# A change to a kernel

A Trainium2 kernel in raw Bass. Each change is traced through the code before it is run; then its result is given, and at the end why.

## The inputs

From the reference program:

~~~python
D_MODEL = 1024
BATCH = 1
SEQ = 256
DEPTH = 1
DEC_BATCH = 8
DEC_SEQ = 8
PAST_LEN = 2048
PAGE_SIZE = 128
LRU_WIDTH = D_MODEL
LRU_HEADS = 16
LRU_BLOCK = LRU_WIDTH // LRU_HEADS
LRU_C = 8.0
CONV_A_WIDTH = 4
SC_WIDTH = D_MODEL
CONV_B_WIDTH = 3
IN_WIDTH = 2 * LRU_WIDTH + 3 * SC_WIDTH + 2 * D_MODEL
N_EXPERTS = 32
TOP_K = 4
D_FF = D_MODEL
SWIGLU_LIMIT = 7.0
SWIGLU_ALPHA = 1.702
MOE_BLOCK = 128
LN_EPS = 1e-5
DEEPNORM_ALPHA = (2.0 * DEPTH) ** 0.25
DEEPNORM_BETA = (8.0 * DEPTH) ** -0.25
kernel_name = "hawk_shortconv_moe_deepnorm_step"
_drawn_inputs = setup_inputs
def setup_inputs(seed: int = 0) -> dict:
    key = jax.random.key(seed)
    ks = jax.random.split(key, 26)
    nrm = lambda k, shape, scale: scale * jax.random.normal(k, shape, jnp.float32)
    u = jax.random.uniform(ks[9], (DEPTH, LRU_WIDTH), jnp.float32, 0.9, 0.999)
    a0 = u ** (1.0 / LRU_C)
    lru_lambda = jnp.log(a0) - jnp.log1p(-a0)
    return {
        "x_prompt": nrm(ks[0], (BATCH, SEQ, D_MODEL), 1.0),
        "x_sample": nrm(ks[1], (DEC_BATCH, DEC_SEQ, D_MODEL), 1.0),
        "state_rglru_h": nrm(ks[2], (DEPTH, DEC_BATCH, LRU_WIDTH), 0.5),
        "state_rglru_conv": nrm(ks[3], (DEPTH, DEC_BATCH, CONV_A_WIDTH - 1, LRU_WIDTH), 1.0),
        "state_shortconv": nrm(ks[4], (DEPTH, DEC_BATCH, CONV_B_WIDTH - 1, SC_WIDTH), 1.0),
        "w_in": nrm(ks[5], (DEPTH, D_MODEL, IN_WIDTH), D_MODEL ** -0.5),
        "b_in": nrm(ks[6], (DEPTH, IN_WIDTH), 0.02),
        "conv_a_w": nrm(ks[7], (DEPTH, CONV_A_WIDTH, LRU_WIDTH), CONV_A_WIDTH ** -0.5),
        "conv_a_b": nrm(ks[8], (DEPTH, LRU_WIDTH), 0.02),
        "lru_wa": nrm(ks[10], (DEPTH, LRU_HEADS, LRU_BLOCK, LRU_BLOCK), LRU_BLOCK ** -0.5),
        "lru_ba": nrm(ks[11], (DEPTH, LRU_WIDTH), 0.02),
        "lru_wx": nrm(ks[12], (DEPTH, LRU_HEADS, LRU_BLOCK, LRU_BLOCK), LRU_BLOCK ** -0.5),
        "lru_bx": nrm(ks[13], (DEPTH, LRU_WIDTH), 0.02),
        "lru_lambda": lru_lambda,
        "conv_b_w": nrm(ks[14], (DEPTH, CONV_B_WIDTH, SC_WIDTH), CONV_B_WIDTH ** -0.5),
        "w_out": nrm(ks[15], (DEPTH, D_MODEL, D_MODEL), DEEPNORM_BETA * D_MODEL ** -0.5),
        "ln1_g": 1.0 + nrm(ks[16], (DEPTH, D_MODEL), 0.02),
        "ln1_b": nrm(ks[17], (DEPTH, D_MODEL), 0.02),
        "router_w": nrm(ks[18], (DEPTH, D_MODEL, N_EXPERTS), D_MODEL ** -0.5),
        "router_b": nrm(ks[19], (DEPTH, N_EXPERTS), 0.01),
        "w_gu": nrm(ks[20], (DEPTH, N_EXPERTS, D_MODEL, 2 * D_FF), D_MODEL ** -0.5),
        "b_gu": nrm(ks[21], (DEPTH, N_EXPERTS, 2 * D_FF), 0.02),
        "w_down": nrm(ks[22], (DEPTH, N_EXPERTS, D_FF, D_MODEL), DEEPNORM_BETA * D_FF ** -0.5),
        "b_down": nrm(ks[23], (DEPTH, N_EXPERTS, D_MODEL), 0.02),
        "ln2_g": 1.0 + nrm(ks[24], (DEPTH, D_MODEL), 0.02),
        "ln2_b": nrm(ks[25], (DEPTH, D_MODEL), 0.02),
    }
def setup_inputs(seed=0):
    import zlib
    import numpy as np
    out = dict(_drawn_inputs(seed))
    spreads = {}
    factors = {'lru_ba': 8.0,
     'lru_bx': 7.129,
     'router_b': 3.084,
     'b_gu': 8.0,
     'b_down': 6.379,
     'ln2_g': 2.85,
     'ln2_b': 2.807}
    for name, (base, spread) in spreads.items():
        noise = np.random.default_rng([zlib.crc32(name.encode()), seed]).standard_normal(out[name].shape)
        drawn = base * np.exp(spread * noise) if base else spread * noise
        out[name] = __import__('jax').numpy.asarray(drawn.astype(out[name].dtype))
    for name, factor in factors.items():
        out[name] = (out[name] * factor).astype(out[name].dtype)
    return out
~~~

## The kernel

This version passes the check below. Parts that the changes do not touch are left out, as marked.

~~~python
from contextlib import ExitStack
import concourse.bass as bass
from concourse import mybir
P = 128
D = 1024
KC = D // P
SEQ, DB, DS = 256, 8, 8
NS = DB * DS
T = SEQ + NS
TILES = [(0, P), (P, P), (2 * P, NS)]
IN_W = 7 * D
NP = 7 * KC
RING = 4
SLOTS, UNITS = 11, 6
HALVED = (0, 1, 2, 4, 10)
SLOT_OF = (2, 0, 1, 4, 3, 5, 6, 7, 8, 9, 10)
FREED, SPLIT = SLOTS, SLOTS + 4
WIDE = 4 * D
LOOP = 14
ALONE = (0, LOOP, LOOP + 2)
AHEAD, FIRST_X = 3, 3
NE, TOPK, FF = 32, 4, 1024
ROWS = 64
MAX_EXTRA = T * TOPK // ROWS
NB = (T + ROWS - 1) // ROWS
HALF = 512
ALPHA = 2.0 ** 0.25
EPS = 1e-5
LIMIT, SW_ALPHA = 7.0, 1.702
XA, GA, BG, CG, V, MA, MB = range(7)
ORDER = [XA, CG, V, GA, BG, MA, MB]
CAW, CAB, LBA, LBX, LAM, CBW, BIN = 0, 32, 40, 48, 56, 64, 88
NPRM = BIN + 7 * KC
ALU = mybir.AluOpType
ACT = mybir.ActivationFunctionType
AX_X = mybir.AxisListType.X
# ... lines 37 to 41 left out
XB, TB, CB = 2, 3, (4, 6, 4)
NEXT_LAST = ((1, 6), (0, 4), (2, 2))
LAST_SUMS = ((1, 6), (0, 4), (2, 0))
T_ORDER = (2, 0, 1)
XT_BANK = {2: 5, 0: 0, 1: 2}
LG_BANK = {2: 4, 0: 5, 1: 0}
PREV, LIST = LOOP - 1, 24
LOWEST, HIGHEST = -3.0e38, 3.0e38
class Chain:
    def __init__(self, eng, sem):
        self.eng, self.sem, self.n, self.off = eng, sem, 0, 0
    def __call__(self, ins):
        ins.then_inc(self.sem, 1)
        self.n += 1
        self.eng.wait_ge(self.sem, self.off + self.n)
def hybrid_layer(nc, x_prompt, x_sample, state_h, state_conv, state_sc, w_in, b_in, conv_a_w,
# ... lines 58 to 62 left out
    with ctx:
        def sb(name, shape, dt=F32):
            return ctx.enter_context(nc.sbuf_tensor(name, shape, dt))
        def sem(name):
            return ctx.enter_context(nc.semaphore(name))
        base = -(-nc.sbuf_base // 32) * 32
        size = (nc.sbuf_usable_end - base) // 32 * 32
        ctx.enter_context(nc.sbuf_tensor("arena", [P, size // 4], F32))
        slot = 4 * WIDE
        XT, X1 = SLOTS * slot, SLOTS * slot + 12 * D
        MID = X1 + 12 * D
        MID_SIZE = 10 * D
        at = [MID + MID_SIZE]
        def place(name, shape, offset, dt=F32):
            return nc.alloc_sbuf_tensor_at(name, shape, dt, offset=base + offset)
        def small_tile(name, shape, dt=F32):
            n = 4
            for d in shape[1:]:
                n *= d
            at[0] += -(-n // 32) * 32
            assert at[0] <= size, at[0] - size
            return place(name, shape, at[0] - -(-n // 32) * 32, dt)
        ring = place("ring", [P, 2 * SLOTS, WIDE // 2], 0)
        raw = place("raw", [P, RING, KC, P], 8 * slot)
        w_hi = place("w_hi", [P, RING, KC, P], 9 * slot, F32R)
        w_lo = place("w_lo", [P, RING, KC, P], 4 * slot, F32R)
        dsm = place("dsm", [P, 2 * D], 7 * slot + 8 * D)
        bias_raw = place("bias_raw", [P, 3 * HALF], 2 * slot)[:, :]
        dat = [0]
        def in_dsm(n):
            dat[0] += n
            assert dat[0] <= 2 * D
            return dsm[:, dat[0] - n:dat[0]]
# ... lines 96 to 108 left out
        st_rows = x1[:, 2, :]
        x_hi = place("x_hi", [P, KC, T], 6 * slot, F32R)
        x_lo = place("x_lo", [P, KC, T], 6 * slot + 10 * D, F32R)
        ln_b = place("ln_b", [P, D], 7 * slot)[:, :]
        ln_g = place("ln_g", [P, D], 7 * slot + 4 * D)[:, :]
# ... lines 114 to 140 left out
        PS = ctx.enter_context(nc.psum_tensor("PS", [P, 8, HALF], F32))
# ... lines 142 to 148 left out
        def halves(ap):
            return ap.rearrange("p (a n) -> p a n", a=2)
        def pr(t):
            return t[:, 0:SEQ]
        def sm(t):
            return t[:, SEQ:T].rearrange("p (b s) -> p b s", b=DB)
# ... lines 155 to 157 left out
        def y_rows(a, low):
            first = ROWS * (a ^ low)
            return ys[first:first + ROWS, a, :]
# ... lines 161 to 169 left out
        def route(n):
            rat[0] += n
            assert rat[0] <= D
            return x_tok[:, 2, rat[0] - n:rat[0]]
# ... lines 174 to 187 left out
        prm_in, st_in, wab_in, misc_in, ln_in = (sem(n) for n in
                                                 ("prm_in", "st_in", "wab_in", "misc_in", "ln_in"))
        raw_in = [sem(f"raw_in{j}") for j in range(RING)]
        hi_ok, lo_ok = sem("hi_ok"), sem("lo_ok")
        wout_in = [sem(f"wout_in{j}") for j in range(4)]
        bias_in, bias_hi, bias_ok = sem("bias_in"), sem("bias_hi"), sem("bias_ok")
# ... lines 194 to 198 left out
        x_turned, prm_turned, st_turned = sem("x_turned"), sem("prm_turned"), sem("st_turned")
        proj_done, proj_taken = sem("proj_done"), sem("proj_taken")
        gates_done, gates_taken = sem("gates_done"), sem("gates_taken")
        wcur_ok = sem("wcur_ok")
        prm_ok = sem("prm_ok")
        xa_free, cv_free, xc_ok, block_ok = sem("xa_free"), sem("cv_free"), sem("xc_ok"), sem("block_ok")
        t_ok, sq_ok = sem("t_ok"), sem("sq_ok")
        xlo_ok = sem("xlo_ok")
        wout_done, shifted = sem("wout_done"), sem("shifted")
        mixhi_ok, mixlo_ok, outhi_ok, outlo_ok = (sem(n) for n in ("mixhi_ok", "mixlo_ok", "outhi_ok", "outlo_ok"))
# ... lines 209 to 231 left out
        def out_rows(j):
            return ring[:, (4, 7, 16, 17)[j], :].rearrange("p (k n) -> p k n", k=2)
        HALF_K = KC // 2
        out_hi = place("out_hi", [P, HALF_K, D], 4 * slot, F32R)
        out_lo2 = [place(f"out_lo{j}", [P, 2, D], (2 * slot, 3 * slot + slot // 2)[j], F32R) for j in range(2)]
        def out_lo(k):
            return out_lo2[k // 2][:, k % 2, :]
        def half_of(n, h):
            if n == 0:
                return ring[:, 5 + h, :]
            if n == 4 and h == 0:
                return x_tok[:, 0:2, :].rearrange("p a n -> p (a n)")
            return ring[:, 2 * SLOT_OF[n % SLOTS] + h, :]
        def rows_at(n):
            return [half_of(n, k // 2)[:, k % 2 * D:(k % 2 + 1) * D] for k in range(4)]
        mix_s = place("mix_s", [P, 2, 2, HALF_K, P], X1, F32R)
        def mix_of(t):
            return mixT[:, 0:HALF_K, t * P:(t + 1) * P]
# ... lines 250 to 252 left out
        def placed(n):
            e, u = n // UNITS, n % UNITS
            if e < NE - 2:
                return e, u
            n -= UNITS * (NE - 2)
            return (NE - 2 + n // 4, n % 4) if n < 8 else (NE - 2 + (n - 8) // 2, 4 + n % 2)
        def landed(n, it):
            twice = 2 if (n - UNITS * LOOP) % SLOTS < 2 * UNITS - SLOTS else 1
            return it * (16 * twice) + 16 * (n // SLOTS + 1 + (n % SLOTS in HALVED))
        def rows_in(i):
            return i + 1 if i < LOOP + 2 else i + 2
        @block.sync
        def _(sp):
            def load_piece(q):
                if q >= RING:
                    sp.wait_ge(lo_ok, q - RING + 1)
                col = ORDER[q % 7] * D + (q // 7) * P
                sp.dma_start(raw[:, q % RING], win_v[:, :, col:col + P]).then_inc(raw_in[q % RING], 16)
            def rows_of_unit(n, e):
                first, u = placed(n)
                e = ds(first if e is None else e, 1)
                if u < 4:
                    return 2, w_gu[0, e, 2 * u * P:2 * (u + 1) * P, :].rearrange("a (p j) n -> p (a j) n", j=2)
                u -= 4
                return 4, w_down[0, e, 4 * u * P:4 * (u + 1) * P, :].rearrange("a (p j) n -> p (a j) n", j=4)
            def load_unit(n, e=None):
                k, src = rows_of_unit(n, e)
                h = 2 * SLOT_OF[n % SLOTS]
                sp.dma_start(ring[:, h:h + 2, :].rearrange("p h (j n) -> p (h j) n", j=k // 2), src)\
                  .then_inc(unit_in[n % SLOTS], 16)
            def load_half(n, j):
                k, src = rows_of_unit(n, None)
                k //= 2
                return sp.dma_start(half_of(n, j).rearrange("p (j n) -> p j n", j=k), src[:, j * k:(j + 1) * k, :])
# ... lines 287 to 291 left out
            for src, n in ((conv_a_w, 32), (conv_a_b, 8), (lru_ba, 8), (lru_bx, 8), (lru_lambda, 8), (conv_b_w, 24)):
                v = src[0] if n > 8 else src
                sp.dma_start(vrows[rows:rows + n, 0, :], v.rearrange("a (c p) -> (a c) p", p=P)).then_inc(prm_in, 16)
                rows += n
# ... lines 296 to 301 left out
            sp.wait_ge(zero_ok, 1)
            for a, w in enumerate((lru_wa, lru_wx)):
                for j in range(2):
                    sp.dma_start(wab[64 * j:64 * j + 64, a, :, 64 * j:64 * j + 64],
# ... lines 306 to 315 left out
            def load_out(j):
                sp.dma_start(out_rows(j), wout_v[:, 2 * j:2 * j + 2, :]).then_inc(wout_in[j], 16)
            for q in range(7, NP):
                load_piece(q)
                if q % 4 == 3 and 7 <= q < 7 + 4 * (KC + 2):
                    k = (q - 7) // 4
                    if k == 6:
# ... lines 323 to 325 left out
                    elif k < KC:
                        load_out(k - 6)
                    else:
                        load_half(10, k - KC).then_inc(unit_in[10], 16)
            sp.dma_start(rw[:, :, :], router_w[0].rearrange("(k p) e -> p k e", p=P)).then_inc(misc_in, 16)
            sp.dma_start(rb[:, 0:NE], router_b[0:1, :].to_broadcast([P, NE])).then_inc(misc_in, 16)
            sp.dma_start(ln_g, ln1_g[0:1, :].to_broadcast([P, D])).then_inc(ln_in, 16)
            for j in range(2, 4):
                sp.wait_ge(lo_ok, NP - 6 + 2 * j)
                load_out(j)
            sp.wait_ge(proj_done, NP)
            sp.dma_start(ln_b, ln1_b[0:1, :].to_broadcast([P, D])).then_inc(ln_in, 16)
            load_unit(6)
# ... lines 339 to 352 left out
            for n in range(SLOTS, UNITS * (LOOP + 2)):
# ... lines 354 to 357 left out
                elif n == SPLIT:
                    load_half(n, 1).then_inc(unit_in[4], 16)
                else:
                    load_unit(n)
            sp.wait_ge(items_ok, 1)
            n_loop = sp.value_load(pairs[0:1, 0:1], min_val=1, max_val=1 + MAX_EXTRA // 2)
            n_more = sp.value_load(pairs[0:1, 1:2], min_val=0, max_val=MAX_EXTRA // 2)
            with sp.If(n_loop > 1):
                with sp.Fori(1, n_loop) as it:
                    for s in range(2):
                        e = sp.value_load(items[0:1, 0, ds(2 * it + (s + 1), 1)], min_val=0, max_val=NE - 1)
                        for u in range(UNITS):
                            j = UNITS * s + u
                            before = (j - SLOTS if j >= SLOTS else
                                      j - 2 * UNITS if j >= 2 * UNITS - SLOTS else j + SLOTS - 2 * UNITS)
                            sp.wait_ge(used, it * (2 * UNITS) + (UNITS * LOOP + before + 1))
                            load_unit(UNITS * LOOP + j, e)
            for n in range(UNITS * (LOOP + 2), UNITS * NE - 2):
                sp.wait_ge(used, n_more * (2 * UNITS) + (n - SLOTS + 1))
                load_unit(n)
            for n in range(UNITS * NE - 2, UNITS * NE):
                sp.wait_ge(used, n_more * (2 * UNITS) + (n - SLOTS + 1))
                for h in range(2):
                    load_half(n, h).then_inc(last_in[n % 2 * 2 + h], 16)
            sp.wait_ge(used, n_more * (2 * UNITS) + (UNITS * NE - SLOTS + 1))
            sp.dma_start(ln2g, ln2_g[0:1, :].to_broadcast([P, D])).then_inc(ln2_in, 16)
            sp.dma_start(ln2b, ln2_b[0:1, :].to_broadcast([P, D])).then_inc(ln2_in, 16)
            for q, (t, _) in enumerate(LAST_SUMS):
                t0, n = TILES[t]
                sp.wait_ge(out_ok, q + 1)
                dst = y_prompt[0, t0:t0 + n, :] if t < 2 else y_sample.rearrange("b s d -> (b s) d")
                sp.dma_start(dst, x1[0:n, t, :]).then_inc(out_sem, 16)
            sp.wait_ge(out_sem, 48)
        @block.gpsimd
        def _(pool):
            pool.memset(ident[:, :], 0.0).then_inc(pool_own, 1)
            pool.memset(upper[:, :], 1.0).then_inc(pool_own, 1)
            pool.memset(ones[:, :], 1.0).then_inc(const_ok, 1)
            pool.wait_ge(pool_own, 2)
            pool.affine_select(out=ident[:, :], in_=ident[:, :], compare_op=ALU.not_equal, fill=1.0,
                               base=0, pattern=[[-1, P]], channel_multiplier=1).then_inc(const_ok, 1)
            pool.affine_select(out=upper[:, :], in_=upper[:, :], compare_op=ALU.is_gt, fill=0.0,
                               base=0, pattern=[[1, P]], channel_multiplier=-1).then_inc(const_ok, 1)
            pool.memset(wab, 0.0).then_inc(zero_ok, 1)
            pool.memset(rb[:, NE:], 0.0).then_inc(pad_ok, 1)
            pool.iota(iota, pattern=[[1, ROWS]], base=1, channel_multiplier=0,
                      allow_small_or_imprecise_dtypes=True).then_inc(const_ok, 1)
            pool.iota(row_no[:, :], pattern=[[0, 1]], base=0, channel_multiplier=1,
                      allow_small_or_imprecise_dtypes=True).then_inc(const_ok, 1)
        @block.scalar
        def _(act):
            def split_high(q):
                act.wait_ge(raw_in[q % RING], 16 * (q // RING + 1))
                if q >= RING:
                    act.wait_ge(proj_done, q - RING + 1)
                act.activation(w_hi[:, q % RING], raw[:, q % RING], ACT.Copy).then_inc(hi_ok, 1)
            act.dma_start(x_tok[0:NS, 2, :], x_sample.rearrange("b s d -> (b s) d")).then_inc(x_in[2], 16)
            for k in range(KC):
                if k == FIRST_X:
                    split_high(0)
                act.wait_ge(x_turned, k + 1)
                act.activation(x_hi[:, k, :], PS[:, k, 0:T], ACT.Copy).then_inc(proj_taken, 1)
            for q in range(1, AHEAD):
                split_high(q)
            act.wait_ge(prm_turned, 1)
            act.activation(prm, PS[:, 6, 0:NPRM], ACT.Copy).then_inc(gates_taken, 1)
            act.wait_ge(st_turned, 1)
            act.activation(stT, PS[:, 7, 0:KC * 48].rearrange("p (k r) -> p k r", k=KC), ACT.Copy)\
               .then_inc(gates_taken, 1)
            split_high(AHEAD)
            act.wait_ge(prm_ok, 1)
            act.activation(spt[:, 0, :], spt[:, 1, :], ACT.Exp, scale=-1.0).then_inc(prm_ok, 1)
            for q in range(NP):
                c, j = q // 7, q % 7
                m = ORDER[j]
                bias = prm[:, BIN + m * KC + c:BIN + m * KC + c + 1]
                if 0 < q < NP - AHEAD:
                    split_high(q + AHEAD)
                if q == 5:
                    act.wait_ge(prm_ok, 3)
                if q == 8:
                    act.wait_ge(bias_in, 128)
                    act.activation(bias4[:, :, :].rearrange("p b n -> p (b n)"), bias_raw, ACT.Copy)\
                       .then_inc(bias_hi, 1)
                act.wait_ge(proj_done, q + 1)
                ps = PS[:, j % 6, 0:T]
                if m == XA:
                    act.wait_ge(xa_free, c + 1)
                    act.activation(xa_p[:, 3:259], pr(ps), ACT.Identity, bias=bias)
                    act.activation(xa_s[:, :, 3:11], sm(ps), ACT.Identity, bias=bias).then_inc(proj_taken, 1)
                elif m in (CG, V, BG):
                    if m == CG:
                        act.wait_ge(block_ok, c + 1)
                    act.activation({CG: cgt, V: vt, BG: bgt}[m], ps, ACT.Identity, bias=bias).then_inc(proj_taken, 1)
                elif m == GA:
                    act.activation(gel, ps, ACT.Gelu_apprx_tanh, bias=bias).then_inc(proj_taken, 1)
                else:
                    dst, o = (tma, c) if m == MA else (tmb, KC + c)
                    act.activation(dst, ps, ACT.Tanh, bias=bhalf[:, o:o + 1], scale=0.5).then_inc(proj_taken, 1)
                if j == 6:
                    act.wait_ge(gates_done, 2 * c + 2)
                    act.activation(ti, PS[:, 7, 0:T], ACT.Tanh, bias=ghalf[:, KC + c:KC + c + 1], scale=0.5)\
                       .then_inc(gates_taken, 1)
                    act.activation(tr, PS[:, 6, 0:T], ACT.Tanh, bias=ghalf[:, c:c + 1], scale=0.5)\
                       .then_inc(gates_taken, 1)
                    act.wait_ge(gates_taken, 2 * c + 4)
                    act.activation(tr, tr, ACT.Tanh, bias=sp2[:, c:c + 1], scale=sp2[:, c:c + 1]).then_inc(t_ok, 1)
                    act.wait_ge(t_ok, c + 1)
                    act.activation(sq, tr, ACT.Sqrt).then_inc(sq_ok, 1)
            def turned(q):
                t0, n = TILES[T_ORDER[q]]
                act.wait_ge(x1_turned, q + 1)
                b = XT_BANK[T_ORDER[q]]
                if n == P:
                    src = PS[:, b:b + 2, :].rearrange("p a (k m) -> p (a k) m", m=P)
                else:
                    src = PS[:, b, :].rearrange("p (k m) -> p k m", m=n)
                act.activation(xT[:, :, t0:t0 + n], src, ACT.Copy).then_inc(x1T_ok, 1)
            act.wait_ge(wcur_ok, KC)
            act.wait_ge(block_ok, HALF_K + 1)
            for t in range(2):
                act.activation(mix_s[:, t, 0], mix_of(t), ACT.Copy).then_inc(mixhi_ok, 1)
            act.wait_ge(proj_done, NP)
            for k in range(HALF_K):
                act.wait_ge(wout_in[k // 2], 16)
                act.activation(out_hi[:, k, :], out_rows(k // 2)[:, k % 2, :], ACT.Copy).then_inc(outhi_ok, 1)
            act.wait_ge(wout_done, 1)
            act.activation(x1[0:NS, 2, HALF:D], PS[64:64 + NS, 4, :], ACT.Copy).then_inc(shifted, 1)
            for q, t in enumerate(T_ORDER):
                n = TILES[t][1]
                act.wait_ge(var_ok, q + 1)
                act.activation(mv[0:n, t, 3:4], mv[0:n, t, 2:3], ACT.Sqrt).then_inc(std_ok, 1)
                if q == 1:
                    turned(0)
            turned(1)
            t0, n = TILES[T_ORDER[2]]
            for h in range(2):
                act.wait_ge(x1_turned, 3 + h)
                act.activation(xT[:, 4 * h:4 * h + 4, t0:t0 + n],
                               PS[:, XT_BANK[T_ORDER[2]] + h, :].rearrange("p (k m) -> p k m", m=n), ACT.Copy)\
                   .then_inc(x1T_ok, 1)
            act.wait_ge(so_turned, 1)
            act.activation(so_rows.rearrange("r (a n) -> r a n", a=2), PS[0:54, 6:8, :], ACT.Copy)\
               .then_inc(so_ok, 1)
            act.wait_ge(top_ok, 3)
            act.activation(ek, ek, ACT.Exp).then_inc(exp_ok, 1)
            def take_xg(count):
                act.wait_ge(xg_done, count)
                act.activation(xg_sb, PS[:, XB, :], ACT.Copy).then_inc(xg_ok, 1)
            def take_xgT(count):
                act.wait_ge(tx_done, count)
                act.activation(xgT_f, PS[:, TB, :], ACT.Copy).then_inc(xgT_ok, 1)
            take_xg(1)
            take_xgT(1)
            act.wait_ge(pos_turned, 1)
            act.activation(posT4[:, :], PS[:, 6, 0:T], ACT.Copy).then_inc(posT_ok, 1)
            act.wait_ge(so_ok, 1)
            row = 0
            for dst, n in ((h_prompt[0], 1), (h_sample[0], 8), (conv_prompt[0, 0], 3),
                           (conv_sample[0].rearrange("b j d -> (b j) d"), 24), (sc_prompt[0, 0], 2),
                           (sc_sample[0].rearrange("b j d -> (b j) d"), 16)):
                act.dma_start(dst, so_rows[row:row + n, :]).then_inc(so_out, 16)
                row += n
            def one_expert(i, it):
                act.wait_ge(gm_ok, 2 * it + (i + 1))
                act.activation(th, gm, ACT.Tanh, scale=SW_ALPHA / 2).then_inc(th_ok, 1)
                if i + 1 < NE:
                    take_xg(2 * it + (rows_in(i) + 1))
                act.wait_ge(ht_done, 2 * it + (i + 1))
                act.activation(hT_f, PS[:, TB, :], ACT.Copy, scale=0.5).then_inc(hT_ok, 1)
                if i + 1 < NE:
                    take_xgT(2 * it + (rows_in(i) + 1))
                act.wait_ge(used, 2 * UNITS * it + UNITS * (i + 1))
                for a in range(2):
                    act.activation(y_rows(a, 0), PS[64 * a:64 * a + 64, XB, :], ACT.Copy).then_inc(yhi_ok, 1)
# ... lines 533 to 544 left out
            i, twice = NE - 1, 2 * n_more
            act.wait_ge(gm_ok, twice + i)
            act.activation(th, gm, ACT.Tanh, scale=SW_ALPHA / 2).then_inc(th_ok, 1)
            take_xg(twice + rows_in(i))
            act.wait_ge(ht_done, twice + i)
            act.activation(hT_f, PS[:, TB, :], ACT.Copy, scale=0.5).then_inc(hT_ok, 1)
            take_xgT(twice + rows_in(i))
            act.wait_ge(gm_ok, twice + (i + 1))
            act.activation(th_last, gm, ACT.Tanh, scale=SW_ALPHA / 2).then_inc(th_ok, 1)
            act.wait_ge(ht_done, twice + (i + 1))
            act.activation(th_last, PS[:, TB, :], ACT.Copy, scale=0.5).then_inc(hT_ok, 1)
            for missing, bank in ((2, XB), (0, 1)):
                act.wait_ge(used, 2 * UNITS * n_more + (UNITS * NE - missing))
                for a in range(2):
                    act.activation(y_rows(a, 0), PS[64 * a:64 * a + 64, bank, :], ACT.Copy).then_inc(yhi_ok, 1)
            for q, (t, _) in enumerate(LAST_SUMS):
                n = TILES[t][1]
                act.wait_ge(sum_ok, q + 1)
                act.activation(mean[0:n, t:t + 1], total[0:n, t:t + 1], ACT.Copy, scale=-1.0 / D).then_inc(mean_ok, 1)
                act.wait_ge(mean_ok, q + 1)
                act.activation(squares[0:n, :], y_acc[0:n, t, :], ACT.Square, bias=mean[0:n, t:t + 1],
                               accum_out=square[0:n, t:t + 1]).then_inc(square_ok, 1)
            act.wait_ge(spread2_ok, 1)
            act.activation(root, spread, ACT.Sqrt).then_inc(root_ok, 1)
            act.wait_ge(so_out, 96)
        @block.tensor
        def _(pe):
            mm = pe.matmul
            def keep_warm(n, bank):
                for _ in range(n):
                    mm(PS[:, bank, :], ones_r[:, :], bias4[:, 0, :], start=True, stop=True)
            def keep_busy(n, bank):
                for _ in range(n):
                    mm(PS[:, bank, 0:P], ones[:, :], ones[:, :], start=True, stop=True)
            pe.wait_ge(const_ok, 1)
            keep_busy(12, 7)
            pe.wait_ge(const_ok, 5)
            def turn_tokens(t, k):
                t0, n = TILES[t]
                return pe.transpose(PS[:, k, t0:t0 + n], x_tok[0:n, t, k * P:(k + 1) * P], ident[0:n, 0:n])
            pe.wait_ge(x_in[0], 16)
            for k in range(KC):
                turn_tokens(0, k)
            pe.wait_ge(x_in[2], 16)
            pe.wait_ge(x_in[1], 16)
            for k in range(KC):
                turn_tokens(2, k)
                turn_tokens(1, k).then_inc(x_turned, 1)
            def turn_rows():
                pe.wait_ge(prm_in, 112)
                pe.transpose(PS[:, 6, 0:BIN], vrows[0:BIN, 0, :], ident[0:BIN, 0:BIN])
                pe.transpose(PS[:, 6, BIN:NPRM], vrows[0:7 * KC, 1, :], ident[0:7 * KC, 0:7 * KC])\
                  .then_inc(prm_turned, 1)
                pe.wait_ge(st_in, 48)
                for k in range(KC):
                    last = pe.transpose(PS[:, 7, k * 48:(k + 1) * 48], st_rows[0:48, k * P:(k + 1) * P],
                                        ident[0:48, 0:48])
                last.then_inc(st_turned, 1)
            for q in range(NP):
                c, j = q // 7, q % 7
                pe.wait_ge(lo_ok, q + 1)
                if q > 0:
                    pe.wait_ge(proj_taken, 7 * c + {0: 8, 6: 9}.get(j, j + 2))
                for k in range(KC):
                    if q == 0:
                        pe.wait_ge(xlo_ok, k + 1)
                    for n, (w, x) in enumerate(((w_hi, x_hi), (w_hi, x_lo), (w_lo, x_hi))):
                        last = mm(PS[:, j % 6, 0:T], w[:, q % RING, k, :], x[:, k, :],
                                  start=(k == 0 and n == 0), stop=(k == KC - 1 and n == 2))
                last.then_inc(proj_done, 1)
                if q == 0:
                    turn_rows()
                if j == 6:
                    pe.wait_ge(wcur_ok, c + 1)
                    pe.wait_ge(xc_ok, c + 1)
                    pe.wait_ge(gates_taken, 2 * c + 2)
                    for a in range(2):
                        mm(PS[:, 6 + a, 0:T], wcur[:, a, :], xc, start=True, stop=True).then_inc(gates_done, 1)
            pe.wait_ge(proj_taken, KC + 7 * KC)
            def project(t, a, ks):
                t0, n = TILES[t]
                out = PS[64 * a:64 * a + n, 4, :] if t == 2 else PS[0:n, 2 * t + a, :]
                first, final = {2: (0, KC - 1), 0: (HALF_K, -1), 1: (-1, KC - 1)}[t]
                for k in ks:
                    last = mm(out, mixT[:, k, t0:t0 + n], out_rows(k // 2)[:, k % 2, a * HALF:(a + 1) * HALF],
                              start=(k == first), stop=(k == final))
                return last
            def project_split(t, a):
                cols = slice(a * HALF, (a + 1) * HALF)
                for k in range(HALF_K):
                    pe.wait_ge(outlo_ok, k + 1)
                    for n, (x, w) in enumerate(((0, out_hi[:, k, :]), (1, out_hi[:, k, :]), (0, out_lo(k)))):
                        last = mm(PS[:, 2 * t + a, :], mix_s[:, t, x, k, :], w[:, cols],
                                  start=(t == 1 and k == 0 and n == 0), stop=(t == 0 and k == HALF_K - 1 and n == 2))
                return last
            for k in range(KC - 1):
                pe.wait_ge(block_ok, k + 2)
                pe.wait_ge(wout_in[k // 2], 16)
                for a in range(2):
                    last = project(2, a, [k])
                if k == HALF_K - 1:
                    last.then_inc(first_read, 1)
            project(0, 0, range(HALF_K, KC - 1))
            pe.wait_ge(block_ok, KC + 1)
            for a in range(2):
                last = project(2, a, [KC - 1])
            last.then_inc(wout_done, 1)
            project(0, 0, [KC - 1])
            project(0, 1, range(HALF_K, KC))
            pe.wait_ge(mixlo_ok, 1)
            for a in range(2):
                project_split(0, a).then_inc(wout_done, 1)
            pe.wait_ge(mixlo_ok, 2)
            for a in range(2):
                last = project_split(1, a)
            last.then_inc(first_free, 1)
            for a in range(2):
                project(1, a, range(HALF_K, KC)).then_inc(wout_done, 1)
            def turn_x1(q, half=None):
                n = TILES[T_ORDER[q]][1]
                pe.wait_ge(x1_ok, q + 1 + (half or 0))
                for k in range(KC) if half is None else range(4 * half, 4 * half + 4):
                    b = XT_BANK[T_ORDER[q]] + (k * n) // HALF
                    o = (k * n) % HALF
                    last = pe.transpose(PS[:, b, o:o + n], x1[0:n, T_ORDER[q], k * P:(k + 1) * P], ident[0:n, 0:n])
                last.then_inc(x1_turned, 1)
            def logits(q):
                t = T_ORDER[q]
                t0, n = TILES[t]
                out = PS[0:n, LG_BANK[t], t * NE:(t + 2) * NE]
                mm(out, ones[0:1, 0:n], rb[0:1, :], start=True, stop=False)
                pe.wait_ge(x1T_ok, q + 1)
                for k in range(KC):
                    if q == 2 and k == KC // 2:
                        pe.wait_ge(x1T_ok, q + 2)
                    blocks = min(2, KC - k)
                    last = mm(out[:, 0:blocks * NE], xT[:, k, t0:t0 + n],
                              rw[:, k:k + blocks, :].rearrange("p a e -> p (a e)"), start=False, stop=(k == KC - 1))
                return last
# ... lines 684 to 699 left out
            pe.wait_ge(mask_ok, 1)
            mm(PS[:, 5, 0:3 * NE], upper_r[:, :], mask[:, :, :].rearrange("p t e -> p (t e)"), start=True, stop=False)
            mm(PS[:, 5, NE:3 * NE], ones_r[:, :], mask[:, 0:2, :].rearrange("p t e -> p (t e)"),
               start=False, stop=False)
            mm(PS[:, 5, 2 * NE:3 * NE], ones_r[:, :], mask[:, 0, :], start=False, stop=True).then_inc(rank_done, 1)
            for t in range(3):
                last = mm(PS[:, 4, 3 * NE:4 * NE], ones_r[:, :], mask[:, t, :], start=(t == 0), stop=(t == 2))
            last.then_inc(cnt_done, 1)
            keep_warm(3, 1)
            pe.wait_ge(so_ok, 1)
            def gather(count):
                pe.wait_ge(oh_ok, count)
                for t, (t0, n) in enumerate(TILES):
                    for a in range(2):
                        last = mm(PS[64 * a:64 * a + 64, XB, :], onehot[0:n, t, :],
                                  x1[0:n, t, a * HALF:(a + 1) * HALF], start=(t == 0), stop=(t == 2))
                last.then_inc(xg_done, 1)
            def turn_x(src, done):
                for v in range(2):
                    for j in range(2):
                        last = pe.transpose(PS[:, TB, (2 * v + j) * P:(2 * v + j + 1) * P],
                                            src[:, 2 * P * v + j:2 * P * (v + 1):2], ident[:, :])
                last.then_inc(done, 1)
            def turn_h(src, done):
                for j in range(4):
                    last = pe.transpose(PS[:, TB, j * P:(j + 1) * P], src[:, j:HALF:4], ident[:, :])
                last.then_inc(done, 1)
            def combine(t, par, bank):
                t0, n = TILES[t]
                for a in range(2):
                    last = mm(PS[0:n, bank + a, :], onehotT[:, par, t0:t0 + n], ys[:, a, :], start=True, stop=True)
                last.then_inc(c_done, 1)
            gather(1)
            def turn_tables():
                pe.wait_ge(pos_ok, 1)
                for t, (t0, n) in enumerate(TILES):
                    last = pe.transpose(PS[:, 6, t0:t0 + n], pos4[0:n, t], ident[0:n, 0:n])
                last.then_inc(pos_turned, 1)
                pe.wait_ge(tab_ok, 1)
                for a in range(2):
                    last = mm(PS[0:1, 5, 128 + a * NE:128 + (a + 1) * NE], tabc[:, a:a + 1], ident[:, 0:NE],
                              start=True, stop=True)
                last.then_inc(tab_done, 1)
            def unit(n, it):
                pe.wait_ge(unit_in[n % SLOTS], landed(n, it))
                if n == FREED:
                    pe.wait_ge(freed_in, 16)
                if n == SPLIT:
                    pe.wait_ge(split_in, 16)
                return rows_at(n)
            def chosen(par):
                return esel4[:, par].rearrange("p a r -> p (a r)")
            def add_bias(par):
                for b in range(2):
                    mm(PS[:, b, :], chosen(par), bias4[:, b, :], start=True, stop=False)
            def add_down_bias(par, bank):
                mm(PS[:, bank, :], chosen(par), bias4[:, 2, :], start=True, stop=False)
            def one_expert(i, it):
                s, n = i % 2, UNITS * i
                def sum_up(t):
                    combine(t, 1 - s, CB[t])
# ... lines 761 to 767 left out
                for u in range(4):
                    if i == 0 and u == 2:
                        turn_tables()
                    w = unit(n + u, it)
                    for j in range(2):
                        for b in range(2):
                            for a in range(2):
                                last = mm(PS[64 * a:64 * a + 64, b, :], xgT[:, 2 * (u % 2) + j, u // 2, :],
                                          w[2 * j + b][:, a * HALF:(a + 1) * HALF],
                                          start=False, stop=(u == 3 and j == 1))
                    last.then_inc(used, 1)
                if i == 0:
                    pe.wait_ge(posT_ok, 1)
                mm(PS[:, TB, 0:T], chosen(s), posT4[:, :], start=True, stop=True).then_inc(spread_done, 1)
                if i > 0:
                    pe.wait_ge(ylo_ok, 2 * it + i)
# ... lines 784 to 805 left out
                for u in range(2):
                    w = unit(n + 4 + u, it)
                    for j in range(4):
                        for a in range(2):
                            last = mm(PS[64 * a:64 * a + 64, XB, :], hT[:, j, u, :],
                                      w[j][:, a * HALF:(a + 1) * HALF],
                                      start=False, stop=(u == 1 and j == 3))
                    last.then_inc(used, 1)
            for i in range(LOOP):
# ... lines 815 to 827 left out
            def gate_up(n):
                for u in range(4):
                    w = unit(n + u, n_more)
                    for j in range(2):
                        for b in range(2):
                            for a in range(2):
                                last = mm(PS[64 * a:64 * a + 64, b, :], xgT[:, 2 * (u % 2) + j, u // 2, :],
                                          w[2 * j + b][:, a * HALF:(a + 1) * HALF],
                                          start=False, stop=(u == 3 and j == 1))
                    last.then_inc(used, 1)
            def spread(s):
                mm(PS[:, TB, 0:T], chosen(s), posT4[:, :], start=True, stop=True).then_inc(spread_done, 1)
            def down(w, h, u, rows, bank):
                for j in rows:
                    for a in range(2):
                        last = mm(PS[64 * a:64 * a + 64, bank, :], h[:, j, u, :],
                                  w[j][:, a * HALF:(a + 1) * HALF], start=False, stop=(u == 1 and j == 3))
                return last
            i, n, twice = NE - 1, UNITS * (NE - 2), 2 * n_more
# ... lines 847 to 875 left out
            for u in range(2):
                w = rows_at(n + 10 + u)
                for half in range(2):
                    pe.wait_ge(last_in[2 * u + half], 16)
                    last = down(w, hT_last, u, (2 * half, 2 * half + 1), 1)
                    if u == 0 and half == 1:
                        pe.wait_ge(ylo_ok, twice + i)
                        pe.wait_ge(c_taken, 6 * n_more + 3 * i)
                        for t, bank in NEXT_LAST:
                            combine(t, 0, bank)
                last.then_inc(used, 1)
            for q, (t, bank) in enumerate(LAST_SUMS):
                pe.wait_ge(c_taken, 6 * n_more + (3 * i + q + 1))
            for a in range(2):
                pe.wait_ge(ylo_ok, 2 * n_more + (NE + a))
                for t, bank in LAST_SUMS:
                    t0, n = TILES[t]
                    last = mm(PS[0:n, bank + a, :], onehotT[:, 1, t0:t0 + n], ys[:, a, :], start=True, stop=True)
                    if a == 1:
                        last.then_inc(c_done, 1)
        @block.vector
        def _(dve):
# ... lines 898 to 900 left out
            def split_low(q):
                dve.wait_ge(hi_ok, q + 1)
                dve.tensor_tensor(w_lo[:, q % RING], raw[:, q % RING], w_hi[:, q % RING].bitcast(F32),
                                  ALU.subtract).then_inc(lo_ok, 1)
            dve.wait_ge(const_ok, 3)
            dve.tensor_copy(upper_r[:, :], upper[:, :])
            dve.tensor_copy(ones_r[:, :], ones[:, :]).then_inc(consts_r, 1)
            for k in range(KC):
                if k == FIRST_X:
                    split_low(0)
                dve.wait_ge(proj_taken, k + 1)
                dve.tensor_tensor(x_lo[:, k, :], PS[:, k, 0:T], x_hi[:, k, :].bitcast(F32), ALU.subtract)\
                   .then_inc(xlo_ok, 1)
            for q in range(1, AHEAD):
                split_low(q)
            dve.wait_ge(gates_taken, 1)
# ... lines 917 to 922 left out
            link(dve.tensor_scalar(sp2, q, 0.0, None, ALU.max))
            split_low(AHEAD)
            dve.wait_ge(prm_ok, 2)
            link(dve.tensor_scalar(s1, ez, 2.0, None, ALU.add))
# ... lines 927 to 937 left out
            def par(col, c):
                return prm[:, ds(c + col, 1)]
            def stt(out, in0, scalar, in1, op0, op1):
                return dve.scalar_tensor_tensor(out=out, in0=in0, scalar=scalar, in1=in1, op0=op0, op1=op1)
            def bias_low(c, a):
                if c == 1:
                    dve.wait_ge(bias_hi, 1)
                rows = slice(64 * a + 32, 64 * a + 64)
                part = bias4[rows, c - 1, :]
                return dve.tensor_tensor(part, bias_raw[rows, (c - 1) * HALF:c * HALF], part.bitcast(F32), ALU.subtract)
            dve.wait_ge(wab_in, 64)
            for c in range(KC):
                def ahead(j):
                    if 7 * c + j < NP:
                        split_low(7 * c + j)
                def taken(j):
                    dve.wait_ge(proj_taken, c * 7 + (KC + j))
                def state(lo, n):
                    return stT[:, ds(c, 1), lo:lo + n].rearrange("p a r -> p (a r)")
                def rows_of(lo, n):
                    return so[:, ds(c, 1), lo:lo + n].rearrange("p a r -> p (a r)")
                def by_seq(ap, j):
                    return ap.rearrange("p (b j) -> p b j", j=j)
# ... lines 961 to 1018 left out
            def statistics(t, n, src, h):
                link(dve.bn_stats(stat[0:n, t, h, :], src[:, h, :]))
            def normalise(t, n, src, count, g, b):
                link(dve.bn_aggr(mv[0:n, t, 0:2], stat[0:n, t, :, :]))
                dve.tensor_scalar(mv[0:n, t, 2:3], mv[0:n, t, 1:2], (4 if count < 3 else 1) * EPS, None, ALU.add)\
                   .then_inc(var_ok, 1)
                dve.wait_ge(var_ok, count + 1)
# ... lines 1026 to 1061 left out
            dve.wait_ge(ln_in, 32)
            for q, t in enumerate(T_ORDER):
                n = TILES[t][1]
                if q == 2:
                    constants()
                for h in range(2):
                    dve.wait_ge(wout_done, {2: 1, 0: 3, 1: 4 + h}[t])
                    cols = slice(h * HALF, (h + 1) * HALF)
                    if t == 2 and h == 1:
                        dve.wait_ge(shifted, 1)
                        mixed = x1[0:n, t, cols]
                    else:
                        mixed = PS[0:n, 2 * t + h, :]
                    link(stt(x1[0:n, t, cols], x_tok[0:n, t, cols], 2 * ALPHA, mixed, ALU.mult, ALU.add))
                    statistics(t, n, halves(x1[0:n, t, :]), h)
                normalise(t, n, halves(x1[0:n, t, :]), q, ln_g, ln_b).then_inc(x1_ok, 1)
            dve.wait_ge(x1_ok, 4)
            for q, t in enumerate(T_ORDER):
                n = TILES[t][1]
                dve.wait_ge(lg_done, q + 1)
# ... lines 1082 to 1091 left out
            def choose(par, e):
                return dve.tensor_copy(esel4[:, par], where4[:, :, ds(e, 1)].to_broadcast([P, 2, ROWS]))
# ... lines 1094 to 1098 left out
            def pick(par, e, b=None):
                for t in range(3):
                    if b is None:
                        last = dve.tensor_scalar(onehot[:, t, :], iota, posm[:, t, e:e + 1], None, ALU.is_equal)
                    else:
                        last = dve.tensor_scalar(onehot[:, t, :], iota, shift[:, ds(b, 1)], posm[:, t, ds(e, 1)],
                                                 ALU.add, ALU.is_equal)
                if par is not None:
                    last = choose(par, e)
                last.then_inc(oh_ok, 1)
# ... lines 1109 to 1139 left out
            def add(t, e, count, bank):
                n = TILES[t][1]
                dve.wait_ge(c_done, count - 3)
                return stt(halves(y_acc[0:n, t, :]), PS[0:n, bank:bank + 2, :], gate[0:n, t, ds(e, 1)],
                           halves(y_acc[0:n, t, :]), ALU.mult, ALU.add)
            def listed(i):
                return dve.value_load(items[0:1, 0, ds(i, 1)], min_val=0, max_val=NE - 1)
            def part(i):
                return dve.value_load(items[0:1, 1, ds(i, 1)], min_val=0, max_val=NB)
            def begin(t):
                n = TILES[t][1]
                return dve.tensor_scalar(y_acc[0:n, t, :], x1[0:n, t, :], ALPHA, None, ALU.mult)
            def low_part(count, bank=XB, halfway=False):
                for a in range(2):
                    dve.wait_ge(yhi_ok, count * 2 + (a - 1))
                    last = dve.tensor_tensor(y_rows(a, 1), PS[64 * a:64 * a + 64, bank, :], y_rows(a, 0).bitcast(F32),
                                             ALU.subtract)
                    if a == 1 or halfway:
                        last.then_inc(ylo_ok, 1)
            def one_expert(i, it, before, row, following):
                s = i % 2
                if i > 0 and i != LOOP + 2:
                    low_part(2 * it + i)
                if i + 1 < NE:
# ... lines 1164 to 1173 left out
                if i == 0:
                    dve.wait_ge(gate_ok, 1)
                    dve.wait_ge(items_ok, 1)
                    dve.wait_ge(used, 5)
                for q, t in enumerate((2, 1, 0)):
                    count = 6 * it + (3 * i + q + 1)
                    last = begin(t) if i == 0 else add(t, before, count, CB[t])
                    last.then_inc(c_taken, 1)
            for i in range(LOOP):
# ... lines 1183 to 1199 left out
            for i in range(LOOP + 2, NE - 2):
                one_expert(i, n_more, e_last if i == LOOP + 2 else i - 1, row_at[:, 0:1], (i + 1,))
            def activate(s, units, count, h):
                dve.wait_ge(used, 2 * UNITS * n_more + units)
                dve.tensor_scalar(gm, gm, LIMIT, None, ALU.min).then_inc(gm_ok, 1)
                link(dve.tensor_scalar(up, up, LIMIT, -LIMIT, ALU.min, ALU.max))
                dve.wait_ge(spread_done, count)
                dve.tensor_scalar(onehotT[:, s, :], PS[:, TB, 0:T], row_at[:, 0:1], None, ALU.is_equal)\
                   .then_inc(ohT_ok, 1)
                dve.wait_ge(th_ok, count)
                link(stt(h, h, 1.0, gm, ALU.add, ALU.mult))
                stt(h, up, 1.0, h, ALU.add, ALU.mult).then_inc(h_ok, 1)
# ... lines 1212 to 1215 left out
            activate(0, UNITS * (i - 1) + 4, twice + i, th)
            for q, t in enumerate((2, 1, 0)):
                add(t, i - 2, 6 * n_more + (3 * (i - 1) + q + 1), CB[t]).then_inc(c_taken, 1)
            activate(1, UNITS * (i - 1) + 8, twice + (i + 1), th_last)
            low_part(twice + i)
            for q, (t, bank) in enumerate(NEXT_LAST):
                add(t, i - 1, 6 * n_more + (3 * i + q + 1), bank).then_inc(c_taken, 1)
            low_part(twice + NE, 1, True)
            dve.memset(mv[NS:P, 2, :], 1.0)
            for q, (t, bank) in enumerate(LAST_SUMS):
                n = TILES[t][1]
                dve.wait_ge(c_done, 6 * n_more + (3 * (NE - 1) + q + 1))
# ... lines 1228 to 1230 left out
            dve.wait_ge(ln2_in, 32)
            for q, (t, _) in enumerate(LAST_SUMS):
                n = TILES[t][1]
                if q == 2:
# ... lines 1235 to 1244 left out
            link(dve.tensor_tensor(inverse, inverse, newton, ALU.mult))
            for q, (t, _) in enumerate(LAST_SUMS):
                n = TILES[t][1]
                stt(x1[0:n, t, :], x1[0:n, t, :], inverse[0:n, t:t + 1], ln2b[0:n, :], ALU.mult, ALU.add)\
                    .then_inc(out_ok, 1)
_INS = ["x_prompt", "x_sample", "state_rglru_h", "state_rglru_conv", "state_shortconv", "w_in", "b_in", "conv_a_w",
        "conv_a_b", "lru_wa", "lru_ba", "lru_wx", "lru_bx", "lru_lambda", "conv_b_w", "w_out", "ln1_g", "ln1_b",
        "router_w", "router_b", "w_gu", "b_gu", "w_down", "b_down", "ln2_g", "ln2_b"]
_OUTS = [(1, SEQ, D), (DB, DS, D), (1, 1, D), (1, 1, 3, D), (1, 1, 2, D), (1, DB, D), (1, DB, 3, D), (1, DB, 2, D)]
def kernel(**inputs):
# ... lines 1255 to 1260 left out
    for name in _INS:
        a = _np.ascontiguousarray(inputs[name])
        arrays[f"in_{name}"] = a
        args.append(nc.dram_tensor(f"in_{name}", a.shape, _mybir.dt.from_np(a.dtype), kind="ExternalInput").ap())
    for i, shape in enumerate(_OUTS):
        args.append(nc.dram_tensor(f"out_{i}", shape, _mybir.dt.float32, kind="ExternalOutput").ap())
# ... lines 1267 to 1270 left out
~~~

## The check

Each version is built for the chip and then run in the instruction-level simulator with its race detector on. The run must end, and the outputs must be finite and agree with the reference within bounds. A version can fail by a data race, a semaphore race, a deadlock, NaN or inf, wrong values, a read of memory that it has not written, or a refusal by the build. The simulator fills memory that was never written with NaN and refuses most reads of bytes that still belong to an earlier tile.

## Change 1, to the kernel above

~~~diff
--- before.py
+++ after.py
@@ -431,7 +431,7 @@
                 c, j = q // 7, q % 7
                 m = ORDER[j]
                 bias = prm[:, BIN + m * KC + c:BIN + m * KC + c + 1]
-                if 0 < q < NP - AHEAD:
+                if 0 < q < NP - AHEAD and q != 6:
                     split_high(q + AHEAD)
                 if q == 5:
                     act.wait_ge(prm_ok, 3)
@@ -464,6 +464,8 @@
                     act.activation(tr, tr, ACT.Tanh, bias=sp2[:, c:c + 1], scale=sp2[:, c:c + 1]).then_inc(t_ok, 1)
                     act.wait_ge(t_ok, c + 1)
                     act.activation(sq, tr, ACT.Sqrt).then_inc(sq_ok, 1)
+                if q == 6:
+                    split_high(q + AHEAD)
             def turned(q):
                 t0, n = TILES[T_ORDER[q]]
                 act.wait_ge(x1_turned, q + 1)
@@ -602,15 +604,24 @@
                 last.then_inc(st_turned, 1)
             for q in range(NP):
                 c, j = q // 7, q % 7
-                pe.wait_ge(lo_ok, q + 1)
+                pe.wait_ge(hi_ok if q == 0 else lo_ok, q + 1)
                 if q > 0:
                     pe.wait_ge(proj_taken, 7 * c + {0: 8, 6: 9}.get(j, j + 2))
-                for k in range(KC):
-                    if q == 0:
-                        pe.wait_ge(xlo_ok, k + 1)
-                    for n, (w, x) in enumerate(((w_hi, x_hi), (w_hi, x_lo), (w_lo, x_hi))):
-                        last = mm(PS[:, j % 6, 0:T], w[:, q % RING, k, :], x[:, k, :],
-                                  start=(k == 0 and n == 0), stop=(k == KC - 1 and n == 2))
+                parts = (w_hi, x_hi), (w_hi, x_lo), (w_lo, x_hi)
+                if q == 0:
+                    for n, (w, x) in enumerate(parts):
+                        if n == 2:
+                            pe.wait_ge(lo_ok, 1)
+                        for k in range(KC):
+                            if n < 2:
+                                pe.wait_ge((proj_taken, xlo_ok)[n], k + 1)
+                            last = mm(PS[:, 0, 0:T], w[:, 0, k, :], x[:, k, :], start=(k == 0 and n == 0),
+                                      stop=(k == KC - 1 and n == 2))
+                else:
+                    for k in range(KC):
+                        for n, (w, x) in enumerate(parts):
+                            last = mm(PS[:, j % 6, 0:T], w[:, q % RING, k, :], x[:, k, :],
+                                      start=(k == 0 and n == 0), stop=(k == KC - 1 and n == 2))
                 last.then_inc(proj_done, 1)
                 if q == 0:
                     turn_rows()
~~~

### Trace

**Step 1. The hunks in order.**
- Hunk 1, ACT projection loop: at q = 6 the early `split_high(9)` is skipped. Touches `raw[:, 1]`, `w_hi[:, 1]`, `raw_in[1]`, `proj_done`, `hi_ok`.
- Hunk 2, the same loop: `split_high(9)` is issued at the end of trip q = 6, after the `j == 6` gate block (`gates_done`, `gates_taken`, `t_ok`, `sq_ok`).
- Hunk 3, PE projection loop: the first wait at q = 0 becomes `hi_ok` 1. The q = 0 products go part by part: eight `w_hi`·`x_hi`, eight `w_hi`·`x_lo`, eight `w_lo`·`x_hi`. The waits are `proj_taken` k+1 in part 0, `xlo_ok` k+1 in part 1, and `lo_ok` 1 before part 2. The output is `PS[:, 0, 0:T]`. For q > 0 the loop is as before, without the q = 0 branch.

**Step 2. Operands of the q = 0 products.** `w_hi[:, 0]` is written by `split_high(0)`, whose increment makes `hi_ok` 1, and PE waits for that. `x_hi[:, k, :]` is written by the ACT copy that takes `proj_taken` to k+1. Only that loop has incremented the semaphore at this point, on one engine, so values 1 to 8 stand for k = 0 to 7. `x_lo[:, k, :]` is covered by `xlo_ok` k+1, and `w_lo[:, 0]` by `lo_ok` 1. Every operand is written before it is read. The dtypes and shapes are unchanged: [128, 128] stationary, 320 moving columns, 1280 bytes of a 2048-byte bank.

**Step 3. Accumulation flags.** `start` is set at k = 0, n = 0 only, which is still the first matmul issued. `stop` is set at k = 7, n = 2, which is still the last. Per the Trainium skill's PSUM page, a first matmul clears the bits of its bank and quadrants and the rest add, so 24 products make one group. Only the order of the fp32 sum differs, so the numbers stay sound if the bank is private.

**Step 4. Who else uses bank 0 when the group opens?** Before the loop, `turn_tokens` puts the transposed tokens at `PS[:, k, t0:t0 + n]`, so chunk k = 0 fills `PS[:, 0, 0:320]`. There are two readers:
- ACT: `act.activation(x_hi[:, k, :], PS[:, k, 0:T], ACT.Copy).then_inc(proj_taken, 1)`.
- DVE: `dve.wait_ge(proj_taken, k + 1)`, then `dve.tensor_tensor(x_lo[:, k, :], PS[:, k, 0:T], x_hi[:, k, :].bitcast(F32), ALU.subtract)` with `.then_inc(xlo_ok, 1)`.

The first q = 0 matmul overwrites columns 0:320 of that bank. It must follow both reads.

**Step 5. First trips of the old and new loops.** Before the change, PE waited `lo_ok` 1 and, at k = 0, `xlo_ok` 1. The latter is the completion of the DVE read of bank 0, so the overwrite was ordered.

After the change, PE waits `hi_ok` 1 and `proj_taken` 1 before the k = 0, n = 0 matmul. The first `xlo_ok` wait stands in part 1, after eight matmuls have been issued into bank 0.

Does `hi_ok` 1 imply the DVE read through some other path? ACT issues `split_high(0)` at `k == FIRST_X`, which is 3, after its copies of k = 0, 1 and 2. Its waits up to there are `x_turned` 1 to 3 (incremented by PE) and `raw_in[0]` 16 (a DMA). For q = 0 the `proj_done` wait is skipped. None of these comes from DVE.

**Step 6. Could PE's own earlier waits cover it?** From the start of its block PE waits `const_ok` 1 and 5 (incremented by pool), `x_in[0]`, `x_in[2]` and `x_in[1]` at 16 (DMA). `keep_busy(12, 7)` adds no wait. There is no DVE increment among them. The lines from the block start to the q loop are all printed.

On the other side, the DVE read at k = 0 waits only `proj_taken` 1. It can start at the same moment as the PE matmul that needs `proj_taken` 1, or later if DVE is still in `upper_r`, `ones_r` or its unseen first lines. Nothing orders the pair.

**Step 7. Does timing matter?** ACT runs two more copies and a 1024-element split before `hi_ok` reaches 1, so DVE would often have finished k = 0. That is only a likelihood. The PSUM page says the hardware does not arbitrate when two engines use one bank and quadrant, and asks for a semaphore guard by bank. The bytes themselves also overlap: PE writes columns 0:320, which DVE reads. This write after read lacks an ordering edge on every schedule.

**Step 8. Other banks at q = 0.** Banks 1 to 5 are next written at q = 1 onward, and banks 6 and 7 by `turn_rows()`. All follow `xlo_ok` 8, waited in part 1 on PE at k = 7, so each DVE read there is done. Only bank 0 lost its guard.

**Step 9. The ring after q = 0.** `split_high(4)` rewrites slot 0 after `proj_done` 1, which comes from the last of the 24 products. The reload of `raw[:, 0]` waits `lo_ok` 1, and that follows both readers of `raw`. Middle trip q = 7: PE waits `lo_ok` 8. Last trip q = 55: PE waits `lo_ok` 56, and ACT splits up to 55 at q = 52. These are unchanged.

**Step 10. The moved `split_high(9)`.** It waits `raw_in[1]` 48 and `proj_done` 6, and both are met before q = 6 finishes. `hi_ok` still goes 9, 10, 11 for pieces 8, 9, 10.

Could it hang? At q = 6 ACT first waits `gates_done` 2, which needs `xc_ok` 1 and `wcur_ok` 1 from DVE. A cycle would need `split_low(9)`, which waits `hi_ok` 10, to stand before those increments in the DVE queue. The placement of `ahead(j)` is left out, so this stays undecided and carries no weight. It would also occur later than q = 0.

**Step 11. Weighing.** The early start of q = 0 gives up the `xlo_ok` 1 wait that protected the transposed tokens in bank 0 from the first matmul. The possible hang in step 10 is later and unproved. The numbers may well come out right, but the race detector should meet the unordered DVE read and PE write of `PS[:, 0, 0:T]` first.

Verdict before the run: it fails with a data race (chance of passing: 4 in 100).

### Result

The version failed with a data race.

~~~text
PsumBankConflict: PSUM bank conflict (core 0): PE WRITE(PS) and the earlier DVE READ(PS) both use PSUM bank 0, partitions 0-31, and nothing orders them: the earlier instruction is DVE instruction #5 and engine PE is only synchronized with DVE instructions through #0.
Prior Instruction I-6774 : DVE TensorTensor wait:S[proj_taken]>=1 out=[dt.float32r@x_lo_58_set:[[2560, 128], [1, 320]]] in=[dt.float32@PS_set:[[4096, 128], [1, 320]], dt.float32@x_hi_57_set:[[2560, 128], [1, 320]]] op=AluOpType.subtract  update:S[xlo_ok]++1
Current Instruction I-1963 :  PE Matmult wait:S[proj_taken]>=1 out=[dt.float32@PS_set:[[4096, 128], [1, 320]]] in=[dt.float32r@x_hi_57_set:[[2560, 128], [1, 320]], dt.float32r@w_hi_51_set:[[4096, 128], [1, 128]]] start_tensor_calc=True stop_tensor_calc=False tile_size=(128, 128) tile_position=(0, 0) 
~~~

## Trying a fix

Step 5 found this fault. I-1963, the first `w_hi`·`x_hi` matmul, waits only `proj_taken` 1 before writing `PS[:, 0, 0:T]`, which DVE's I-6774 still reads. A repair can restore `xlo_ok` 1 before that first matmul; part 1 waits too late.

~~~diff
--- before.py
+++ after.py
@@ -610,4 +610,5 @@
                 parts = (w_hi, x_hi), (w_hi, x_lo), (w_lo, x_hi)
                 if q == 0:
+                    pe.wait_ge(xlo_ok, 1)
                     for n, (w, x) in enumerate(parts):
                         if n == 2:
~~~

`xlo_ok` 1 is the completion of the DVE subtraction on bank 0, so every q = 0 matmul now follows it. That subtraction needs only `proj_taken` 1, and ACT takes that without any product, so the wait closes no cycle. The other chunks stay in banks 1 to 7, which part 0 does not write. The remaining risk is the moved `split_high(9)`: if the left-out `ahead` calls put `split_low(9)` before the first gate increments, a deadlock now shows. That seems less likely than a pass. Chance of passing: 85 in 100.

The patched version passed the check.

The run confirms that bank 0's old tokens are now read before the first product; the patched version was not run on a chip. The patch cures the fault and gives up only the overlap of part 0 with the first DVE subtraction. The message shows `proj_taken` 1 as the wait that I-1963 carries; PE also waits `hi_ok` 1 in front of it, which adds no order after DVE. The moved `split_high(9)` ended without deadlock but was not tested alone.

## Why change 1 failed

A matmul that opens a group must follow every other engine's read of the old data in its bank, in the quadrants that the matmul writes: the Trainium skill's PSUM page asks for a semaphore guard by bank and quadrant. Before the change, the `xlo_ok` wait at k = 0 was that guard. The wait for `lo_ok` 1, which the change also moved behind the first matmul, came after the read too, since DVE issues `split_low(0)` behind its subtractions of k = 0 to 2.

A chip is exposed too: that page says a collision raises `PSUM_COLLISION` and the reader mostly gets wrong data. The write also destroys the bytes being read. How often timing would make them meet was not measured. Two ACT copies and one split always stand between `proj_taken` 1 and `hi_ok` 1, but nothing bounds how late DVE reads.

The trace in hindsight. The forecast was right, and by the reported cause. Step 5 decided it, and step 6 closed the remaining paths through pool and DMA. Recounted, these hold: `const_ok` reaches 5, piece 9 waits `raw_in[1]` 48 and `proj_done` 6, and the last early split is piece 55 at q = 52. Step 10's "both are met before q = 6 finishes" is too strong for `raw_in[1]` 48: the products of q = 6 do not wait for the load of piece 9, so it may land later, and ACT then waits for it. Step 10 left a possible hang open because the placement of `ahead(j)` is left out. The patched version has the same moved `split_high(9)` and ends, so the simulator meets no deadlock there.

To carry over. When an accumulation loop is reordered so that its first matmul starts earlier, check that every other engine's earlier access to the output bank, in the quadrants that the matmul writes, is still ordered before that matmul, and do not check only the waits for the matmul's operands.
